# A change to a kernel

A Trainium2 kernel in Tile. Each change is traced through the code before it is run; then its result is given, and at the end why.

## The inputs

From the reference program:

~~~python
D_MODEL = 1024
BATCH = 1
SEQ = 2048
DEPTH = 1
CHUNK = 64
Q_BLOCK = 128
ROPE_THETA = 500000.0
ROPE_FRACTION = 4
LN_EPS = 1e-5
A_HEADS = 8
A_HEAD_DIM = 64
A_WIDTH = A_HEADS * A_HEAD_DIM
IDX_HEADS = 8
IDX_DIM = 32
TOPK_MAX = 256
B_HEADS = 4
B_HEAD_DIM = 64
B_WIDTH = B_HEADS * 2 * B_HEAD_DIM
MEM_LEN = 256
C_HEADS = 4
C_HEAD_DIM = 128
C_WIDTH = C_HEADS * C_HEAD_DIM
N_BRANCH = 3
DEEPNORM_ALPHA = (2.0 * DEPTH) ** 0.25
DEEPNORM_BETA = (8.0 * DEPTH) ** -0.25
IN_SPLITS = (
    A_HEADS * A_HEAD_DIM,
    A_HEAD_DIM,
    A_HEAD_DIM,
    A_WIDTH,
    IDX_HEADS * IDX_DIM,
    IDX_DIM,
    IDX_HEADS,
    B_WIDTH,
    B_WIDTH,
    B_WIDTH,
    B_WIDTH,
    C_WIDTH,
    C_WIDTH,
    N_BRANCH * D_MODEL,
)
VALUE_SPLITS = (2, 9)
IN_WIDTH = sum(IN_SPLITS)
kernel_name = 'hybrid_dsa_diffattn_memxattn_deepnorm'
_drawn_inputs = setup_inputs
def setup_inputs(seed: int = 0) -> dict:
    key = jax.random.key(seed)
    ks = jax.random.split(key, 16)
    f32 = jnp.float32
    x = jax.random.normal(ks[0], (BATCH, SEQ, D_MODEL), f32)
    mem = jax.random.normal(ks[1], (BATCH, MEM_LEN, D_MODEL), f32)
    ln_in_g = 1.0 + 0.02 * jax.random.normal(ks[2], (D_MODEL,), f32)
    ln_in_b = 0.02 * jax.random.normal(ks[3], (D_MODEL,), f32)
    col_scale = jnp.concatenate([jnp.full((s,), DEEPNORM_BETA if i in VALUE_SPLITS else 1.0, f32)
                                 for i, s in enumerate(IN_SPLITS)])
    w_in = jax.random.normal(ks[4], (DEPTH, D_MODEL, IN_WIDTH), f32) * (D_MODEL ** -0.5) * col_scale
    kv_scale = jnp.concatenate([jnp.ones((C_WIDTH,), f32), jnp.full((C_WIDTH,), DEEPNORM_BETA, f32)])
    w_mem_kv = jax.random.normal(ks[5], (DEPTH, D_MODEL, 2 * C_WIDTH), f32) * (D_MODEL ** -0.5) * kv_scale
    diff_lambda = 0.1 * jax.random.normal(ks[6], (DEPTH, 4, B_HEAD_DIM), f32)
    diff_norm_g = 1.0 + 0.02 * jax.random.normal(ks[7], (DEPTH, 2 * B_HEAD_DIM), f32)
    w_proj_a = jax.random.normal(ks[8], (DEPTH, A_WIDTH, D_MODEL), f32) * (A_WIDTH ** -0.5) * DEEPNORM_BETA
    w_proj_b = jax.random.normal(ks[9], (DEPTH, B_WIDTH, D_MODEL), f32) * (B_WIDTH ** -0.5) * DEEPNORM_BETA
    w_proj_c = jax.random.normal(ks[10], (DEPTH, C_WIDTH, D_MODEL), f32) * (C_WIDTH ** -0.5) * DEEPNORM_BETA
    w_out = jax.random.normal(ks[11], (DEPTH, D_MODEL, D_MODEL), f32) * (D_MODEL ** -0.5) * DEEPNORM_BETA
    ln_g = 1.0 + 0.02 * jax.random.normal(ks[12], (DEPTH, D_MODEL), f32)
    ln_b = 0.02 * jax.random.normal(ks[13], (DEPTH, D_MODEL), f32)
    return {'x': x, 'mem': mem, 'ln_in_g': ln_in_g, 'ln_in_b': ln_in_b, 'w_in': w_in,
            'w_mem_kv': w_mem_kv, 'diff_lambda': diff_lambda, 'diff_norm_g': diff_norm_g,
            'w_proj_a': w_proj_a, 'w_proj_b': w_proj_b, 'w_proj_c': w_proj_c, 'w_out': w_out,
            'ln_g': ln_g, 'ln_b': ln_b}
def setup_inputs(seed=0):
    import zlib
    import numpy as np
    out = dict(_drawn_inputs(seed))
    spreads = {}
    factors = {'mem': 8.0,
     'ln_in_g': 2.759,
     'w_mem_kv': 8.0,
     'diff_lambda': 15.645,
     'diff_norm_g': 64.0,
     'w_proj_a': 8.0,
     'w_proj_c': 8.0,
     'ln_g': 8.346,
     'ln_b': 7.941}
    for name, (base, spread) in spreads.items():
        noise = np.random.default_rng([zlib.crc32(name.encode()), seed]).standard_normal(out[name].shape)
        drawn = base * np.exp(spread * noise) if base else spread * noise
        out[name] = __import__('jax').numpy.asarray(drawn.astype(out[name].dtype))
    for name, factor in factors.items():
        out[name] = (out[name] * factor).astype(out[name].dtype)
    return out
~~~

## The kernel

This version passes the check below. Parts that the changes do not touch are left out, as marked.

~~~python
import math
from contextlib import ExitStack
import concourse.bass as bass
import concourse.tile as tile
from concourse import mybir
from concourse._compat import with_exitstack
from concourse.masks import make_identity
F32 = mybir.dt.float32
F32R = mybir.dt.float32r
BF16 = mybir.dt.bfloat16
F16 = mybir.dt.float16
I32 = mybir.dt.int32
# ... lines 13 to 15 left out
PSUM = bass.MemoryType.PSUM
DRAM = bass.MemoryType.DRAM
S = 2048
D = 1024
NB = S // 128
NP = NB // 2
NQ = NB // 4
KT = D // 128
# ... lines 24 to 26 left out
LAM_INIT = 0.8 - 0.6 * math.exp(0.0)
NEG = -1e30
LOW = -3e38
LAM_MAX = 1e24
PB = 4
EC = 1024
GV = 3
AHEAD = 1
EARLY = 4
WO = (1, 1)
# ... lines 37 to 42 stand in the diff
C_IQ, C_IK, C_IW = 1152, 1408, 1440
C_BQ, C_BK, C_BV, C_BG = 1448, 1960, 2472, 2984
C_CQ, C_CG, C_MG = 3496, 4008, 4520
IN_W = 7592
W_AI = 424
@with_exitstack
def tile_layer(ctx, tc, x, mem, ln_in_g, ln_in_b, w_in, w_mem_kv, diff_lambda, diff_norm_g,
               w_proj_a, w_proj_b, w_proj_c, w_out, ln_g, ln_b, rope, out):
    nc = tc.nc
    V, A, G, PE, SP = nc.vector, nc.scalar, nc.gpsimd, nc.tensor, nc.sync
    def rows(ap1d, n):
        return bass.AP(tensor=ap1d.tensor, offset=ap1d.offset, ap=[[0, 128], [1, n]])
    def split(H, L, src, eh, el):
        if eh is G:
            G.tensor_scalar(H, src, 1.0, 1.0, op0=ALU.mult, op1=ALU.mult)
        elif eh is A:
            A.copy(H, src)
        else:
            V.tensor_copy(H, src)
        el.tensor_tensor(L, src, H.bitcast(F32), op=ALU.subtract)
    def mm3(ps, lH, lL, rH, rL, start, stop):
        PE.matmul(ps, lH, rH, start=start, stop=False)
        PE.matmul(ps, lH, rL, start=False, stop=False)
        PE.matmul(ps, lL, rH, start=False, stop=stop)
# ... lines 67 to 69 left out
    ht_d = [dram(f"ht_d{b}", [128, KT, 128]) for b in range(8)]
    h_d = [dram(f"h_d{b}", [128, D]) for b in range(NB)]
    qa_d = [[dram(f"qa_d{j}_{p}", [2, 256, 256]) for p in range(NP)] for j in range(2)]
    qi_d = [[dram(f"qi_d{j}_{p}", [2, 128, 256]) for p in range(NP)] for j in range(2)]
    ka_d = dram("ka_d", [128, S])
    va_d = dram("va_d", [128, NB, 128])
    ki_d = dram("ki_d", [128, S])
    iw_d = dram("iw_d", [128, NB, 8])
    bias_d = [dram(f"bias_d{b}", [128, (b + 1) * 128], BF16) for b in range(NB)]
    qb_d = [[dram(f"qb_d{j}_{p}", [2, 256, 256]) for p in range(NP)] for j in range(2)]
    kb_d = [[dram(f"kb_d{j}_{q}", [2, 256, 512]) for q in range(NQ)] for j in range(2)]
    vb_d = [[dram(f"vb_d{j}_{p}", [2, 128, 2, 256]) for p in range(NP)] for j in range(2)]
# ... lines 82 to 84 left out
    sg_d = [[dram(f"sg_d{r}_{q}", [128, 4, 512]) for q in range(NQ)] for r in range(3)]
    tm_d = [[dram(f"tm_d{r}_{q}", [128, KT, 512]) for q in range(NQ)] for r in range(3)]
    oa_d = [dram(f"oa_d{b}", [128, 512]) for b in range(NB)]
    ob_d = [dram(f"ob_d{b}", [128, 512]) for b in range(NB)]
    mg_d = [dram(f"mg_d{p}", [128, KT, 256]) for p in range(NP)]
    const = ctx.enter_context(tc.tile_pool(name="const", bufs=1))
    idf = const.tile([128, 128], F32, name="idf")
    make_identity(nc, idf)
    idr = const.tile([128, 128], F32R, name="idr")
    V.tensor_copy(idr, idf)
    diag = const.tile([128, 128], F32, name="diag")
    V.memset(diag, 0.0)
    V.memset(diag[0:64, 64:128], NEG)
    mhalf = const.tile([128, 1], F32, name="mhalf")
    V.memset(mhalf, -0.5)
    def rstd_of(pool, dst, var, mul):
        G.tensor_scalar(dst, var, mul, EPS, op0=ALU.mult, op1=ALU.add)
        G.tensor_tensor(dst, dst, mhalf, op=ALU.pow)
    def norm_stats(pool, src, n=2):
        st = pool.tile([128, 4, 6], F32, name="st")[:, :n]
        for i in range(n):
            V.bn_stats(st[:, i], src[:, D // n * i:D // n * (i + 1)])
        mv = pool.tile([128, 2], F32, name="mv")
        V.bn_aggr(mv, st)
        rs = pool.tile([128, 1], F32, name="rs")
        rstd_of(pool, rs, mv[:, 1:2], 1.0)
        return mv[:, 0:1], rs
    def rope_apply(pool, view, nh, half, c0, p):
        w = 2 * half
        r = rp[:, 2 * p:2 * p + 2]
        ct = r[:, :, None, c0:c0 + w].to_broadcast([128, 2, nh, w])
        sn = r[:, :, None, c0 + w:c0 + w + half].to_broadcast([128, 2, nh, half])
        sp = r[:, :, None, c0 + w + half:c0 + 2 * w].to_broadcast([128, 2, nh, half])
        t = pool.tile([128, 2, nh, w], F32, name="rt", tag="rt", bufs=2)
        last_rope[0] = G.tensor_tensor(t[:, :, :, :half], view[:, :, :, half:w], sn, op=ALU.mult).ins
        G.tensor_tensor(t[:, :, :, half:w], view[:, :, :, :half], sp, op=ALU.mult)
        G.tensor_tensor(view[:, :, :, :w], view[:, :, :, :w], ct, op=ALU.mult)
        G.tensor_tensor(view[:, :, :, :w], view[:, :, :, :w], t, op=ALU.add)
    def w_view(w, r0, nk, c0, n):
        return bass.AP(tensor=w.tensor, offset=w.offset + r0 * w.shape[-1] + c0,
                       ap=[[w.shape[-1], 128], [128 * w.shape[-1], nk], [1, n]])
    def pool(name, bufs, space=None, side="left"):
        kw = {} if space is None else {"space": space}
        return tc.alloc_tile_pool(name=name, bufs=bufs, side=side, reuse_waits="tile", **kw)
    hTp = pool("hTp", 1)
    H4 = hTp.tile([128, 2, 2, KT, 512], F32R, name="H4")
# ... lines 131 to 133 left out
    def hT_of(b):
        return H4[:, b // 4 % 2, :, :, 128 * (b % 4):128 * (b % 4 + 1)]
# ... lines 136 to 138 left out
    dqs = pool("dqs", 2, PSUM)
# ... lines 140 to 143 left out
    rp = dp.tile([128, NB, 48], F32, name="rp", bufs=1)
# ... lines 145 to 151 left out
    def part_hT(h, xt, i, bank, t0):
        psp, tag, nb = bank
        ps = psp.tile([128, 4, 128], F32, name="psT", tag=tag, bufs=nb)
        for c in range(4):
            PE.transpose(ps[:, c], xt[:, c * 128:(c + 1) * 128], idf)
# ... lines 157 to 160 left out
    def prologue(b, banks):
        xt = xin[b]
        mu, rs = norm_stats(p1, xt)
        if b < 8:
            nb = p1.tile([128, 1], F32, name="nb")
            G.tensor_scalar(nb, mu, rs, -1.0, op0=ALU.mult, op1=ALU.mult)
            A.activation(xt, xt, AF.Identity, bias=nb, scale=rs)
        else:
            V.tensor_scalar(xt, xt, mu, rs, op0=ALU.subtract, op1=ALU.mult)
        (V if b < GV else G).tensor_tensor(xt, xt, gin, op=ALU.mult)
        V.tensor_tensor(xt, xt, bin_, op=ALU.add)
        SP.dma_start(h_d[b], xt)
        to_hT(hT_of(b), xt, banks)
    def save_hT(b):
        xt = p1.tile([128, KT, 128], F32, name="xt")
        h = hT_of(b).bitcast(F32)
        G.tensor_tensor(xt, h[:, 0], h[:, 1], op=ALU.add)
        SP.dma_start(ht_d[b], xt)
    def reload(b):
        xt = p1.tile([128, KT, 128], F32, name="xt")
        SP.dma_start(xt, ht_d[b])
        h = hT_of(b)
        split(h[:, 0], h[:, 1], xt, A, V)
    def heads_out(o, groups, stores):
# ... lines 185 to 189 left out
        else:
            pt = dqs.tile([128, n, 2, 128], F32, name="dpt", bufs=1)
        for u, (c0, cn) in enumerate(groups):
            for i in range(2):
                PE.transpose(pt[:cn, u, i], o[:, i, c0:c0 + cn], idf)
        for u0, u1 in ((0, 2),) if groups[-1][1] == 128 else ((0, n - 1), (n - 1, n)):
            cn = groups[u0][1]
            with tc.high_priority():
                split(e[:cn, 0, u0:u1], e[:cn, 1, u0:u1], pt[:cn, u0:u1], A, V)
        ef = e.bitcast(F32)
        for dst, src in stores(ef):
            SP.dma_start(dst, src)
    def load_win(cols, eh=G, el=G, rpool=None):
        w = dw.tile([128, 2, KT, 256], F32R, name="w")
        n = sum(c for _, c in cols)
        for i in range(2):
            if rpool is None:
                raw = dw.tile([128, 4, 256], F32, name="wr", bufs=1)
            else:
                raw = rpool.tile([128, 4, 256], F32, name="wr")
            o0 = 0
            for c0, cn in cols:
                SP.dma_start(raw[:, :, o0:o0 + cn], w_view(w_in, i * 512, 4, c0, cn))
                o0 += cn
            split(w[:, 0, 4 * i:4 * i + 4, :n], w[:, 1, 4 * i:4 * i + 4, :n], raw[:, :, :n], eh, el)
        return w
    def dense(kind, half, cols, idx, w=None):
# ... lines 217 to 232 stand in the diff
                h = hT_of(2 * p + i)
                for k in range(KT):
# ... lines 235 to 240 stand in the diff
            if half == 0 and i:
                w = xw.tile([128, 2, 4, W_AI], F32R, name="w1", bufs=1)
            else:
                w = dw.tile([128, 2, KT, 256], F32R, name="w")
                w = w.rearrange("p a k c -> p (a k c)")[:, :8 * W_AI].rearrange("p (a k c) -> p a k c", a=2, k=4)
            W.append(w)
            for c0, cols in ((0, [(C_AK, 128), (C_IQ, 128)]), (256, [(C_IQ + 128, W_AI - 256)])):
                n = sum(c for _, c in cols)
                raw = dw.tile([128, 4, 256], F32, name="wr", bufs=1)
# ... lines 250 to 253 left out
                split(w[:, 0, :, c0:c0 + n], w[:, 1, :, c0:c0 + n], raw[:, :, :n], A if half == 0 else G, G)
        for p in range(4 * half, 4 * half + 4):
            ps = [dqs.tile([128, 512], F32, name="dps") for _ in range(2)]
            for a in range(2):
                for i in range(2):
                    h = hT_of(2 * p + i)
                    for k in range(4):
                        kk = 4 * a + k
                        mm3(ps[i][:, :W_AI], h[:, 0, kk], h[:, 1, kk], W[a][:, 0, k], W[a][:, 1, k], kk == 0, kk == KT - 1)
            with tc.high_priority():
                o = [dw.tile([128, 2, 256], F32, name="do", bufs=3) for _ in range(2)]
                with tc.high_priority():
# ... lines 266 to 270 left out
    def emit_gate(kind, idx, g, q, ps):
        if kind == "cq":
            for a in range(2):
                o = dw.tile([128, 512], F32R, name="do", bufs=3)
                if a == 0:
                    A.copy(o, ps)
                    H = o
                else:
                    V.tensor_tensor(o, ps, H.bitcast(F32), op=ALU.subtract)
                SP.dma_start(cq_d[q][:, 2 * idx + g, a], o.bitcast(F32))
            return
        r, j = idx
        o = dw.tile([128, 512], F32, name="do", bufs=3)
        A.activation(o, ps, AF.Tanh, scale=0.5)
        if kind == "sg":
            V.scalar_tensor_tensor(o, o, 1.0, ps, op0=ALU.add, op1=ALU.mult)
        SP.dma_start((sg_d if kind == "sg" else tm_d)[r][q][:, 2 * j + g], o)
    def emit(kind, idx, p, ps, n, o=None):
        if kind != "bv" and o is None:
            o = dw.tile([128, 2, 256], F32, name="do", bufs=3)
        if kind == "bv":
            v = dp.tile([128, 2, 2, 2, 128], F32R, name="de", bufs=4)
            with tc.high_priority():
# ... lines 294 to 296 left out
            SP.dma_start(vb_d[idx][p].rearrange("h p i e -> p h (i e)"),
                         v.bitcast(F32).rearrange("p h i a d -> p h (i a d)"))
            return
        if ps is not None:
            with tc.high_priority():
                A.copy(o[:, :, :n], ps[:, :, :n])
        tok = slice(256 * p, 256 * p + 256)
        if kind in ("aq", "bq", "bk"):
            v = o.rearrange("p i (h d) -> p i h d", d=64)
            rope_apply(dp, v, 4, 8, 0, p)
            if kind == "bk":
                dst = kb_d[idx][p // 2][:, :, 256 * (p % 2):256 * (p % 2) + 256]
            else:
                dst = {"aq": qa_d, "bq": qb_d}[kind][idx][p]
            heads_out(o, [(0, 128), (128, 128)],
                      lambda e: [(dst.rearrange("a (u p) t -> p (a u) t", u=2), e.rearrange("p a u i t -> p (a u) (i t)"))])
        elif kind == "ai0":
# ... lines 314 to 324 left out
        else:
# ... lines 326 to 331 left out
            iwt = dp.tile([128, 2, 8], F32, name="iwt")
            V.tensor_scalar(iwt, o[:, :, 160:168], 1.0 / 16.0, None, op0=ALU.mult)
            SP.dma_start(iw_d[:, 2 * p:2 * p + 2], iwt)
    def dense_ai(half):
        for j in range(2):
            dense("aq", half, [(C_AQ + 256 * j, 256)], j, W0 if half == 0 and j == 0 else None)
        early[0] = False
        dense_ai01(half)
    def dense_b(half):
# ... lines 341 to 355 stand in the diff
        for t in range(2):
            for i in range(2):
                xt = dw.tile([128, 512], F32, name="do", bufs=3)
                SP.dma_start(xt, mem[t * 128:(t + 1) * 128, 512 * i:512 * (i + 1)])
                part_hT(hm[0], xt, i, (dqs, "dpt", 1), 128 * t)
    def dense_mem(j):
        w = dw.tile([128, 2, KT, 256], F32R, name="w")
        for i in range(2):
            raw = dw.tile([128, 4, 256], F32, name="wr", bufs=1)
            SP.dma_start(raw, w_view(w_mem_kv, i * 512, 4, 256 * j, 256))
            split(w[:, 0, 4 * i:4 * i + 4], w[:, 1, 4 * i:4 * i + 4], raw, G, G)
        ps = dqs.tile([128, 2, 256], F32, name="dps")
        for i in range(2):
            c = slice(i * 128, (i + 1) * 128)
            if j < 2:
                for k in range(KT):
                    mm3(ps[:, i], w[:, 0, k, c], w[:, 1, k, c], hm[0][:, 0, k], hm[0][:, 1, k], k == 0, k == KT - 1)
            else:
                for k in range(KT):
                    mm3(ps[:, i], hm[0][:, 0, k, c], hm[0][:, 1, k, c], w[:, 0, k], w[:, 1, k], k == 0, k == KT - 1)
        for i in range(2):
            o = dw.tile([128, 2, 256], F32R, name="do", bufs=3)
            if j < 2:
                split(o[:, 0], o[:, 1], ps[:, i], A, V)
                SP.dma_start(mk_d[:, 2 * j + i], o.bitcast(F32))
            else:
                h0 = 2 * (j - 2)
                ov = o.rearrange("p a (h d) -> p (a h d)", d=128).rearrange("p (h a d) -> p h a d", h=2, a=2)
                pv = ps[:, i].rearrange("p (h d) -> p h d", d=128)
                split(ov[:, :, 0], ov[:, :, 1], pv, A, V)
                SP.dma_start(mv_d[:, i, h0:h0 + 2].rearrange("p h a d -> p (h a d)"),
                             o.bitcast(F32).rearrange("p a c -> p (a c)"))
    for b in range(1, 8):
        load_x(b, xp)
        if b == 1:
            SP.dma_start(gin, rows(ln_in_g, D))
            SP.dma_start(bin_, rows(ln_in_b, D))
            W0 = load_win([(C_AQ, 256)], A, G, xw)
# ... lines 394 to 404 left out
    def load_ki(half):
        for p in range(4 * half, 4 * half + 4):
# ... lines 407 to 412 left out
    def topk_group(blocks):
# ... lines 414 to 417 left out
        for b in sorted(blocks, reverse=True):
            L = (b + 1) * 128
            cost = {0: (L * 1.04 + 130), 1: L * 0.833 + 280}
# ... lines 421 to 423 left out
        sall = tk.tile([128, sum(b + 1 for b in blocks) * 128], F32, name="sall")
        off = 0
        for b in blocks:
            L = (b + 1) * 128
            s = sc[b] = sall[:, off:off + L]
            off += L
            QI = []
            for j in range(2):
                qi = tk.tile([128, 4, 128], F32R, name="qi", bufs=3)
                src = qi_d[j][b // 2][:, :, (b % 2) * 128:(b % 2 + 1) * 128].rearrange("a (h d) t -> a d h t", h=4)
                for r in range(4):
                    SP.dma_start(qi.bitcast(F32)[32 * r:32 * r + 32], src[r // 2])
# ... lines 436 to 439 left out
            for h in range(8):
                for c0 in range(0, L, 512):
                    cn = min(512, L - c0)
                    ps = tq.tile([128, 512], F32, name="ips")
                    for e0 in range(0, cn, 256):
                        en = min(256, cn - e0)
                        PE.matmul(ps[:, e0:e0 + en], QI[h // 4][:, h % 4], KI[(c0 + e0) // 256][:, :en], start=True, stop=True)
# ... lines 447 to 450 left out
                    A.activation(r[:, :cn], ps[:, :cn], AF.Relu)
                    if h == 0:
                        V.tensor_scalar(s[:, c0:c0 + cn], r[:, :cn], iw[:, h:h + 1], None, op0=ALU.mult)
                    else:
                        V.scalar_tensor_tensor(s[:, c0:c0 + cn], r[:, :cn], iw[:, h:h + 1], s[:, c0:c0 + cn],
                                               op0=ALU.mult, op1=ALU.add)
            V.memset(s[0:64, L - 64:L], LOW)
# ... lines 458 to 462 left out
        for i, b in enumerate(blocks):
# ... lines 464 to 468 left out
        ja = tk.tile([128, S], BF16, name="ja", tag="ir", bufs=3)
        jd = tk.tile([128, S], BF16, name="jd", tag="ir", bufs=3)
        pf = tk.tile([128, S], F16, name="pf", tag="ir", bufs=3)
# ... lines 472 to 475 left out
        def count(i, b, t, op, dst):
            L = (b + 1) * 128
            V.tensor_scalar(jd[:, :L], sc[b], t.bitcast(F32)[:, i:i + 1], None, op0=op, op1=ALU.add,
                            accum_out=dst[:, i:i + 1])
        V.memset(thr, 0)
        for p in range(31, -1, -1):
# ... lines 482 to 486 left out
            for i, b in enumerate(blocks):
                L = (b + 1) * 128
                if on_act[b]:
                    A.activation(ja[:, :L], sc[b], AF.Sign, bias=thr.bitcast(F32)[:, i:i + 1], scale=-1.0,
# ... lines 491 to 493 left out
            V.tensor_tensor(bit, cnt, lim, op=ALU.is_le)
# ... lines 495 to 498 left out
        V.tensor_scalar(low, pre, 0xFFFF, None, op0=ALU.bitwise_and)
        V.tensor_scalar(low, low, 1, None, op0=ALU.add)
        V.tensor_scalar(car, low, 16, None, op0=ALU.logical_shift_right)
        V.tensor_scalar(low, low, 0xFFFF, None, op0=ALU.bitwise_and)
        V.tensor_scalar(cand, pre, 16, 0xFFFF, op0=ALU.logical_shift_right, op1=ALU.bitwise_and)
        V.tensor_tensor(cand, cand, car, op=ALU.add)
        V.tensor_scalar(cand, cand, 16, None, op0=ALU.logical_shift_left)
        V.tensor_tensor(cand, cand, low, op=ALU.bitwise_or)
        to_float(thr, cand)
        V.memset(cnt, 0.0)
        for i, b in enumerate(blocks):
# ... lines 510 to 512 left out
        V.tensor_tensor(bit, cnt, lim, op=ALU.is_ge)
# ... lines 514 to 517 left out
        for i, b in enumerate(blocks):
            L = (b + 1) * 128
            t = tf.bitcast(F32)[:, i:i + 1]
            e, g, m = ja[:, :L], jd[:, :L], pf.bitcast(BF16)[:, :L]
            G.tensor_scalar(e, sc[b], t, None, op0=ALU.is_equal)
            count(i, b, tf, ALU.is_gt, cnt)
            V.tensor_scalar(need[:, i:i + 1], cnt[:, i:i + 1], -1.0, float(TOPK), op0=ALU.mult, op1=ALU.add)
            V.tensor_tensor_scan(pf[:, :L], ones.to_broadcast([128, L]), e, 0.0, op0=ALU.mult, op1=ALU.add)
            V.scalar_tensor_tensor(e, pf[:, :L], need[:, i:i + 1], e, op0=ALU.is_le, op1=ALU.mult)
            V.tensor_tensor(e, e, g, op=ALU.add)
            V.tensor_scalar(m, e, -NEG, NEG, op0=ALU.mult, op1=ALU.add)
            SP.dma_start(bias_d[b], m)
    load_ki(0)
    topk_group(list(range(2, 8)))
    with tc.issue_after(rope0):
        for b in range(8):
            save_hT(b)
    dense_b(0)
    for b in range(8, NB):
        load_x(b, p1)
        with tc.high_priority():
            prologue(b, [(tq, "ips", 4)])
    dense_ai(1)
    load_ki(1)
    topk_group([8, 9, 10, 11])
    topk_group([12, 13, 14, 15])
# ... lines 544 to 552 stand in the diff
    V.tensor_tensor(dlp, dl[:, :, 0, :], dl[:, :, 1, :], op=ALU.mult)
    ds2 = const.tile([128, 2], F32, name="ds2")
    V.tensor_reduce(ds2, dlp, axis=AX.X, op=ALU.add)
    de = const.tile([128, 2], F32, name="de")
    V.tensor_scalar(ds2, ds2, 87.0, None, op0=ALU.min)
    A.activation(de, ds2, AF.Exp)
    nlam = const.tile([128, 1], F32, name="nlam")
    V.tensor_tensor(nlam, de[:, 1:2], de[:, 0:1], op=ALU.subtract)
    V.tensor_scalar(nlam, nlam, -LAM_INIT, None, op0=ALU.add)
    V.tensor_scalar(nlam, nlam, LAM_MAX, -LAM_MAX, op0=ALU.min, op1=ALU.max)
    dp.release()
    dq2.release()
# ... lines 565 to 575 stand in the diff
            PE.matmul(ps[:, :cn], q[0], k, start=True, stop=False)
            PE.matmul(ps[:, :cn], q[1], k, start=False, stop=True)
            if bias is not None:
                V.tensor_tensor_reduce(P[:, c0:c0 + cn], ps[:, :cn], bias[:, c0:c0 + cn], scale=-0.125, scalar=-LOW,
                                       op0=ALU.add, op1=ALU.min, accum_out=mx[:, col, nch:nch + 1])
                nch += 1
            else:
                last = c0 + cn == L
                n0 = cn - 128 if last else cn
                if n0:
                    V.tensor_scalar(P[:, c0:c0 + n0], ps[:, :n0], -0.125, None, op0=ALU.mult, op1=ALU.min,
                                    accum_out=mx[:, col, nch:nch + 1])
                    nch += 1
                if last:
# ... lines 590 to 650 stand in the diff
                for i in range(kn):
# ... lines 652 to 677 stand in the diff
    aps = pool("aps", 1, PSUM, "right")
    KA = apl.tile([128, S], F32R, name="KA2", bufs=1)
    SP.dma_start(KA.bitcast(F32), ka_d)
    VA = apl.tile([128, NB, 128], F32R, name="VA2", bufs=1)
    SP.dma_start(VA.bitcast(F32), va_d)
    def attn_a(b):
        L = (b + 1) * 128
        Q = []
        for j in range(2):
            q = apl.tile([128, 4, 2, 128], F32R, name="aq")
            Q.append(q)
            for a in range(2):
                src = qa_d[j][b // 2][a].rearrange("(c d) t -> d c t", d=64)[:, :, (b % 2) * 128:(b % 2 + 1) * 128]
                for d in range(2):
                    SP.dma_start(q.bitcast(F32)[d * 64:(d + 1) * 64, :, a], src)
        bias = None
        if b >= 2:
            bias = apl.tile([128, S], BF16, name="bias", bufs=1)
            SP.dma_start(bias[:, :L], bias_d[b])
        ne = -(-L // EC)
        sm = apl.tile([128, 8, ne], F32, name="asm")
        ss = apl.tile([128, 8], F32, name="ass")
        o = apl.tile([128, 8, 64], F32, name="ao", bufs=1)
        rc = apl.tile([128, 8], F32, name="arc")
        for h4 in range(2):
            os = apl.tile([128, 4, 128], F32, name="os")
            for h2 in range(2):
                mx = apl.tile([128, 2, 6], F32, name="amx")
                nm = apl.tile([128, 2], F32, name="anm")
                P = []
                for e in range(2):
                    hd = 4 * h4 + 2 * h2 + e
                    p = apl.tile([128, S], F32, name="AP", bufs=4)
                    P.append(p)
                    nch = attn_logits((Q[h4][:, hd % 4, 0], Q[h4][:, hd % 4, 1]), lambda c0, cn: KA[:, c0:c0 + cn], b, p, mx, e, bias)
                    V.tensor_reduce(nm[:, e:e + 1], mx[:, e, :nch], axis=AX.X, op=ALU.min)
                    for i, c0 in enumerate(range(0, L, EC)):
                        c1 = min(L, c0 + EC)
                        A.activation(p[:, c0:c1], p[:, c0:c1], AF.Exp, bias=nm[:, e:e + 1], scale=-1.0,
                                     accum_out=sm[:, hd, i:i + 1])
                o_ps = aps.tile([128, 2, 128], F32, name="aops", tag="ao")
                for k0 in range(0, b + 1, 2):
                    kn = min(2, b + 1 - k0)
                    pt = aps.tile([128, 2, 2, 128], F32, name="apt", bufs=2)
                    for i in range(kn):
                        for e in range(2):
                            PE.transpose(pt[:, i, e], P[e][:, (k0 + i) * 128:(k0 + i + 1) * 128], idf)
                    pr = apl.tile([128, 2, 2, 2, 128], F32R, name="apr", bufs=APR)
                    split(pr[:, 0, :kn], pr[:, 1, :kn], pt[:, :kn], A, V)
                    for i in range(kn):
                        for a in range(2):
                            PE.matmul(o_ps.rearrange("p a d -> p (a d)"), VA[:, k0 + i],
                                      pr[:, a, i].rearrange("p e q -> p (e q)"),
                                      start=(k0 + i == 0 and a == 0), stop=(k0 + i == b and a == 1))
                A.copy(os[:, 2 * h2:2 * h2 + 2], o_ps)
            ot = aps.tile([128, 4, 2, 64], F32, name="ot", tag="ao")
            for e in range(4):
                PE.transpose(ot[:, e].rearrange("p a d -> p (a d)"), os[:, e], idf)
            V.tensor_reduce(ss[:, 4 * h4:4 * h4 + 4], sm[:, 4 * h4:4 * h4 + 4], axis=AX.X, op=ALU.add)
            V.reciprocal(rc[:, 4 * h4:4 * h4 + 4], ss[:, 4 * h4:4 * h4 + 4])
            oo = o[:, 4 * h4:4 * h4 + 4]
            V.tensor_reduce(oo, ot.rearrange("p h a d -> p h d a"), axis=AX.X, op=ALU.add)
            V.tensor_tensor(oo, oo, rc[:, 4 * h4:4 * h4 + 4, None].to_broadcast([128, 4, 64]), op=ALU.mult)
# ... lines 741 to 753 stand in the diff
    yp = pool("yp", 2)
    yw = pool("yw", YT)
    yq = pool("yq", 1, PSUM)
    def load_w(dst, raws, rname, w, k0, rbufs=None):
        out = []
        for k in range(4):
            t = dst[:, k]
            for n in range(2):
                c = slice(512 * n, 512 * n + 512)
                raw = raws.tile([128, 512], F32, name=rname, bufs=rbufs)
                SP.dma_start(raw, w_view(w, (k0 + k) * 128, 1, 512 * n, 512)[:, 0])
                split(t[:, 0, c], t[:, 1, c], raw, A, V)
            out.append(t)
        return out
    def gated(pool, psp, pname, o, s, r, b, oT):
        t = slice(128 * (b % 2), 128 * (b % 2) + 128)
        SP.dma_start(s, sg_d[r][b // 4][:, :, 128 * (b % 4):128 * (b % 4) + 128])
        ps = psp.tile([128, 4, 128], F32, name=pname, bufs=2 if pname == "cps" else 1)
# ... lines 772 to 778 stand in the diff
        y = psp.tile([128, 2, 256], F32, name="yps", bufs=bufs)
        for i in range(2):
            c = slice(256 * u + 128 * i, 256 * u + 128 * i + 128)
            for k in range(4):
                mm3(y[:, i], w[k][:, 0, c], w[k][:, 1, c], oT[:, 0, k], oT[:, 1, k], k == 0, k == 3)
        with tc.high_priority():
            V.scalar_tensor_tensor(t, t, 1.0, y, op0=ALU.add, op1=ALU.mult)
    HW = H4.rearrange("p q a k t -> p q (a k t)").rearrange("p q (k a c) -> p q k a c", k=4, a=2)
    wb = load_w(HW[:, 0], yw, "yt", w_proj_b, 0)
# ... lines 788 to 793 left out
    def attn_c(b, oT):
        t0 = 128 * (b % 2)
        tok = slice(t0, t0 + 128)
        s = yp.tile([128, 4, 128], F32, name="ys")
        tok4 = slice(128 * (b % 4), 128 * (b % 4) + 128)
        SP.dma_start(s, sg_d[2][b // 4][:, :, tok4])
        mx = yp.tile([128, 4], F32, name="cmx")
        sm = yp.tile([128, 4], F32, name="csm")
        rc = yp.tile([128, 4], F32, name="crc")
        for g in range(2):
# ... lines 804 to 806 left out
            for e in range(2):
                h = 2 * g + e
                mm3(ps[:, e], cqT[:, e, 0], cqT[:, e, 1], mkT[:, h, 0], mkT[:, h, 1], True, True)
            V.tensor_reduce(mx[:, 2 * g:2 * g + 2], ps, axis=AX.X, op=ALU.max)
            V.tensor_scalar(mx[:, 2 * g:2 * g + 2], mx[:, 2 * g:2 * g + 2], -CS, None, op0=ALU.mult)
            P = yp.tile([128, 2, 256], F32, name="cP")
            for e in range(2):
                h = 2 * g + e
                A.activation(P[:, e], ps[:, e], AF.Exp, bias=mx[:, h:h + 1], scale=CS, accum_out=sm[:, h:h + 1])
            V.reciprocal(rc[:, 2 * g:2 * g + 2], sm[:, 2 * g:2 * g + 2])
            V.tensor_scalar(rc[:, 2 * g:2 * g + 2], rc[:, 2 * g:2 * g + 2], 0.5, None, op0=ALU.mult)
            for e in range(2):
                h = 2 * g + e
                G.tensor_scalar(P[:, e], P[:, e], rc[:, h:h + 1], None, op0=ALU.mult)
            pt = yq.tile([128, 2, 2, 128], F32, name="cps", bufs=2)
            for e in range(2):
                for t in range(2):
                    PE.transpose(pt[:, e, t], P[:, e, t * 128:(t + 1) * 128], idf)
            pr = yp.tile([128, 2, 2, 2, 128], F32R, name="cpr", bufs=1)
            split(pr[:, :, :, 0], pr[:, :, :, 1], pt, A, V)
            po = yq.tile([128, 2, 2, 128], F32, name="cps", bufs=2)
            for e in range(2):
                h = 2 * g + e
                for t in range(2):
                    PE.matmul(po[:, e].rearrange("p a d -> p (a d)"), mv[:, t, h, 0],
                              pr[:, e, t].rearrange("p a d -> p (a d)"), start=(t == 0), stop=False)
                    PE.matmul(po[:, e, 0], mv[:, t, h, 1], pr[:, e, t, 0], start=False, stop=(t == 1))
# ... lines 834 to 836 left out
            G.tensor_tensor(oo, oo, s[:, 2 * g:2 * g + 2], op=ALU.mult)
# ... lines 838 to 847 left out
    for p in range(NP):
# ... lines 849 to 857 left out
        for u in range(4):
            G.tensor_tensor(T[u], T[u], T[4 + u], op=ALU.add)
# ... lines 860 to 879 left out
    def accs(ap, bufs):
        return [ap.tile([128, 2, 256], F32, name="facc", bufs=bufs) for _ in range(4)]
# ... lines 882 to 897 left out
    SP.dma_start(gln, rows(ln_g, D))
    bln = fp.tile([128, D], F32, name="bln", bufs=1)
    SP.dma_start(bln, rows(ln_b, D))
    MT = {}
    def ready(p):
# ... lines 903 to 910 left out
        MT[p] = fp.tile([128, 2, KT, 256], F32R, name="fmT", bufs=AHEAD + 1)
        for u in range(4):
            H, L = (MT[p][:, a, 2 * u:2 * u + 2] for a in range(2))
            A.activation(H, acc[u], AF.Copy, scale=0.5)
            V.scalar_tensor_tensor(L, acc[u], 0.5, H.bitcast(F32), op0=ALU.mult, op1=ALU.subtract)
    def stage2(b):
# ... lines 917 to 919 left out
        nz = 4 if b == NB - 1 else 2
        for n in range(nz):
            c = slice(n * (D // nz), (n + 1) * (D // nz))
            z = fq.tile([128, 512], F32, name="fz")[:, :D // nz]
            for k in range(KT):
                mm3(z, mT[:, 0, k], mT[:, 1, k], wo[k][:, 0, c], wo[k][:, 1, c], k == 0, k == KT - 1)
            V.scalar_tensor_tensor(hh[:, c], hh[:, c], ALPHA, z, op0=ALU.mult, op1=ALU.add)
        mu, rs = norm_stats(fp, hh, nz)
        if b < NB - 1:
            V.tensor_scalar(hh, hh, mu, rs, op0=ALU.subtract, op1=ALU.mult)
            G.tensor_tensor(hh, hh, gln, op=ALU.mult)
# ... lines 931 to 933 left out
        for c in (slice(0, 512), slice(512, 1024)):
# ... lines 935 to 952 left out
def _rope_table():
# ... lines 954 to 957 left out
    for r in (16, 8):
        half = r // 2
# ... lines 960 to 991 left out
~~~

## The check

Each version is built for the chip and then run in the instruction-level simulator with its race detector on. The run must end, and the outputs must be finite and agree with the reference within bounds. A version can fail by a data race, a semaphore race, a deadlock, NaN or inf, wrong values, a read of memory that it has not written, or a refusal by the build. The simulator fills memory that was never written with NaN and refuses most reads of bytes that still belong to an earlier tile. Tile gives a tile its slot at its first write; tiles of one tag take their slots in the order in which the code first writes them, while other ready work may be reordered; a deadlock over slots is found when the kernel is built. The race detector takes semaphore waits and drains, with what follows from them, as order. Queue order serves between TensorE's matmuls and transposes, except in the row-tile case below; on another engine it does not order a compute instruction's write after an earlier compute instruction's read, whatever the distance. It also counts as data races, when nothing orders them, two engines on one PSUM bank and 32-partition quadrant, reads included; two matmuls from different row tiles of one tiling mode into one bank and quadrant; and two Pool instructions in which different Q7 cores both read or both write the same 16 partitions, the cores being counted from each operand's start partition. A wait on an engine's compute instruction covers its earlier compute instructions. Most reads of SBUF or PSUM bytes last written under another tensor's name are refused, padding included.

## Change 1, to the kernel above

~~~diff
--- before.py
+++ after.py
@@ -37,6 +37,8 @@
 YT = 8
 YO = 1
 APR = 2
+GB = (1, 11)
+FILL = (2.4, 0.14)
 SQ_SCALE = 2.0 ** -80
 SQ_LIM = 3.4028234663852886e38 * SQ_SCALE
 C_AQ, C_AK, C_AV, C_AG = 0, 512, 576, 640
@@ -217,16 +219,6 @@
         n = sum(c for _, c in cols)
         if w is None:
             w = load_win(cols, A if early[0] else G)
-        if kind in ("cq", "sg", "tm"):
-            for q in range(2 * half, 2 * half + 2):
-                for g in range(2):
-                    c = slice(g * 128, (g + 1) * 128)
-                    ps = dqs.tile([128, 512], F32, name="dps")
-                    for k in range(KT):
-                        mm3(ps, w[:, 0, k, c], w[:, 1, k, c], H4[:, q % 2, 0, k], H4[:, q % 2, 1, k], k == 0, k == KT - 1)
-                    with tc.high_priority():
-                        emit_gate(kind, idx, g, q, ps)
-            return
         for p in range(4 * half, 4 * half + 4):
             ps = dqs.tile([128, 2, 256], F32, name="dps")
             for i in range(2):
@@ -235,6 +227,18 @@
                     mm3(ps[:, i, :n], h[:, 0, k], h[:, 1, k], w[:, 0, k, :n], w[:, 1, k, :n], k == 0, k == KT - 1)
             with tc.high_priority():
                 emit(kind, idx, p, ps, n)
+    def gate_steps(kind, half, c0, idx):
+        w = load_win([(c0, 256)])
+        for q in range(2 * half, 2 * half + 2):
+            for g in range(2):
+                c = slice(g * 128, (g + 1) * 128)
+                ps = dqs.tile([128, 512], F32, name="dps")
+                for k in range(KT):
+                    mm3(ps, w[:, 0, k, c], w[:, 1, k, c], H4[:, q % 2, 0, k], H4[:, q % 2, 1, k], k == 0, k == KT - 1)
+                    if k == KT - 1:
+                        with tc.high_priority():
+                            emit_gate(kind, idx, g, q, ps)
+                    yield 0.69
     def dense_ai01(half):
         W = []
         for i in range(2):
@@ -341,15 +345,18 @@
         for kind, c0 in (("bk", C_BK), ("bv", C_BV), ("bq", C_BQ)):
             for j in range(2):
                 dense(kind, half, [(c0 + 256 * j, 256)], j)
-    def dense_g(half, between=()):
-        jobs = [("cq", C_CQ + 256 * j, j) for j in range(2)]
-        jobs += [("sg", c0 + 256 * j, (r, j)) for r, c0 in ((1, C_BG), (2, C_CG), (0, C_AG)) for j in range(2)]
-        jobs += [("tm", C_MG + 1024 * r + 256 * j, (r, j)) for r in (1, 2, 0) for j in range(4)]
+    JOBS = [("cq", C_CQ + 256 * j, j) for j in range(2)]
+    JOBS += [("sg", c0 + 256 * j, (r, j)) for r, c0 in ((1, C_BG), (2, C_CG), (0, C_AG)) for j in range(2)]
+    JOBS += [("tm", C_MG + 1024 * r + 256 * j, (r, j)) for r in (1, 2, 0) for j in range(4)]
+    def gates(half, jobs, between=()):
         between = list(between)
         for i, (kind, c0, idx) in enumerate(jobs):
-            dense(kind, half, [(c0, 256)], idx)
-            if between and i % 3 == 1:
+            yield from gate_steps(kind, half, c0, idx)
+            if between and i % 2 == 0:
                 between.pop(0)()
+    def run(steps):
+        for _ in steps:
+            pass
     hm = []
     def mem_setup():
         hm.append(mp.tile([128, 2, KT, 256], F32R, name="hm"))
@@ -544,9 +551,9 @@
     tq.release()
     tk.release()
     dense_b(1)
-    g08 = const.tile([128, 128], F32, name="g08")
-    SP.dma_start(g08, rows(diff_norm_g, 128))
-    V.tensor_scalar(g08, g08, 1.0 - LAM_INIT, None, op0=ALU.mult)
+    gnb = const.tile([128, 1], F32, name="gnb")
+    SP.dma_start(gnb, diff_norm_g.rearrange("(p o) -> p o", o=1))
+    V.tensor_scalar(gnb, gnb, 0.5 * (1.0 - LAM_INIT), None, op0=ALU.mult)
     dl = p1.tile([128, 2, 2, 64], F32, name="dl", bufs=1)
     SP.dma_start(dl.rearrange("p a b c -> p (a b c)"), rows(diff_lambda, 256))
     dlp = p1.tile([128, 2, 64], F32, name="dlp", bufs=1)
@@ -565,11 +572,10 @@
     bp = pool("bp", 2, side="right")
     lgp = pool("lgp", 2, PSUM, "right")
     bs = pool("bs", 1, PSUM, "right")
-    def attn_logits(q, kt, b, P, mx, col, bias):
+    def attn_logits(q, kt, b, P, mx, col, bias, gap=None):
         L = (b + 1) * 128
         nch = 0
-        c0 = 0
-        while c0 < L:
+        for c0 in (range(0, L, 512) if gap is None else range((L - 1) // 512 * 512, -1, -512)):
             cn = min(512, L - c0)
             ps = lgp.tile([128, 512], F32, name="lg")
             k = kt(c0, cn)
@@ -590,61 +596,70 @@
                     V.tensor_tensor_reduce(P[:, L - 128:L], ps[:, n0:cn], diag, scale=-0.125, scalar=-LOW,
                                            op0=ALU.add, op1=ALU.min, accum_out=mx[:, col, nch:nch + 1])
                     nch += 1
-            c0 += cn
+            if gap is not None:
+                gap()
         return nch
     KG, VG = {}, {}
-    for hd in range(4):
-        def granule(g):
-            kg = bp.tile([128, 2, 512], F32R, name="kg", bufs=4)
-            vg = bp.tile([128, 4, 256], F32R, name="vg", bufs=4)
-            for i in range(2):
-                p = 2 * g + i
-                c = 2 * (hd % 2)
-                SP.dma_start(kg.bitcast(F32)[64 * i:64 * i + 64],
-                             kb_d[hd // 2][g][i].rearrange("(c d) t -> d c t", d=64)[:, c:c + 2])
-                SP.dma_start(vg.bitcast(F32)[:, 2 * i:2 * i + 2], vb_d[hd // 2][p][hd % 2])
-            KG[hd, g], VG[hd, g] = kg, vg
-        Q = {}
-        def load_q(p):
-            qp = Q[p] = bp.tile([128, 2, 2, 256], F32R, name="bq")
-            for a in range(2):
-                c = 2 * (hd % 2)
-                src = qb_d[hd // 2][p][a].rearrange("(c d) t -> d c t", d=64)[:, c:c + 2]
-                for d in range(2):
-                    SP.dma_start(qp.bitcast(F32)[d * 64:(d + 1) * 64, :, a], src)
-        order = list(range(NB - 1, -1, -1) if hd % 2 else range(NB))
-        load_q(order[0] // 2)
-        for g in (range(3, -1, -1) if hd % 2 else range(4)):
-            granule(g)
-        for b in order:
+    def load_k(hd, g):
+        kg = KG[hd, g] = bp.tile([128, 2, 512], F32R, name="kg", bufs=4)
+        c = 2 * (hd % 2)
+        for i in range(2):
+            SP.dma_start(kg.bitcast(F32)[64 * i:64 * i + 64],
+                         kb_d[hd // 2][g][i].rearrange("(c d) t -> d c t", d=64)[:, c:c + 2])
+    def load_v(hd, g):
+        vg = VG[hd, g] = bp.tile([128, 4, 256], F32R, name="vg", bufs=4)
+        for i in range(2):
+            SP.dma_start(vg.bitcast(F32)[:, 2 * i:2 * i + 2], vb_d[hd // 2][2 * g + i][hd % 2])
+    Q = {}
+    def load_q(hd, p):
+        qp = Q[hd, p] = bp.tile([128, 2, 2, 256], F32R, name="bq")
+        for a in range(2):
+            c = 2 * (hd % 2)
+            src = qb_d[hd // 2][p][a].rearrange("(c d) t -> d c t", d=64)[:, c:c + 2]
+            for d in range(2):
+                SP.dma_start(qp.bitcast(F32)[d * 64:(d + 1) * 64, :, a], src)
+    class unit_b:
+        def __init__(self, hd, b):
+            self.hd, self.b = hd, b
+            self.slots = 1 if b < 8 else 2
+        def logits(self, gap):
+            hd, b = self.hd, self.b
             L = (b + 1) * 128
-            if b // 2 not in Q:
-                load_q(b // 2)
-            q = Q[b // 2][:, :, :, (b % 2) * 128:(b % 2 + 1) * 128]
+            if (hd, b // 2) not in Q:
+                load_q(hd, b // 2)
+            q = Q[hd, b // 2][:, :, :, (b % 2) * 128:(b % 2 + 1) * 128]
             mx = bp.tile([128, 2, 6], F32, name="mx")
             nm = bp.tile([128, 2], F32, name="nm")
-            sm = bp.tile([128, 2], F32, name="sm")
-            P = []
+            sm = bp.tile([128, 2], F32, name="sm", bufs=4)
+            if b < 8:
+                both = bp.tile([128, 2, 1024], F32, name="P", bufs=PB)
+            P = self.P = []
             for c in range(2):
-                if b < 8 and c == 1:
-                    p = both[:, 1]
-                elif b < 8:
-                    both = bp.tile([128, 2, 1024], F32, name="P", bufs=PB)
-                    p = both[:, 0]
-                else:
-                    p = bp.tile([128, S], F32, name="P", bufs=PB)
+                p = both[:, c] if b < 8 else bp.tile([128, S], F32, name="P", bufs=PB)
                 P.append(p)
                 nch = attn_logits((q[:, c, 0], q[:, c, 1]),
-                                  lambda c0, cn: KG[hd, c0 // 512][:, c, :cn], b, p, mx, c, None)
+                                  lambda c0, cn: KG[hd, c0 // 512][:, c, :cn], b, p, mx, c, None, gap)
                 V.tensor_reduce(nm[:, c:c + 1], mx[:, c, :nch], axis=AX.X, op=ALU.min)
                 A.activation(p[:, :L], p[:, :L], AF.Exp, bias=nm[:, c:c + 1], scale=-1.0,
                              accum_out=sm[:, c:c + 1])
-            rc = bp.tile([128, 2], F32, name="rc")
+            if b % 4 == 0 and hd < 3:
+                load_k(hd + 1, b // 4)
+            rc = self.rc = bp.tile([128, 2], F32, name="rc", bufs=4)
             V.reciprocal(rc, sm)
             cf = bp.tile([128, 1], F32, name="cf")
             V.scalar_tensor_tensor(cf, sm[:, 0:1], rc[:, 1:2], nlam, op0=ALU.mult, op1=ALU.mult)
             V.scalar_tensor_tensor(P[0][:, :L], P[1][:, :L], cf, P[0][:, :L], op0=ALU.mult, op1=ALU.add)
+        def values(self, gap):
+            hd, b = self.hd, self.b
+            P = self.P
             o_ps = bs.tile([128, 2, 128], F32, name="ops")
+            def av(k0, kn, pr):
+                for i in range(kn):
+                    v = VG[hd, (k0 + i) // 4][:, (k0 + i) % 4]
+                    for a in range(2):
+                        PE.matmul(o_ps.rearrange("p a d -> p (a d)"), pr[:, a, i], v,
+                                  start=(k0 + i == 0 and a == 0), stop=(k0 + i == b and a == 1))
+            before = None
             for k0 in range(0, b + 1, 4):
                 kn = min(4, b + 1 - k0)
                 pt = bs.tile([128, 4, 128], F32, name="pt", bufs=2)
@@ -652,26 +667,60 @@
                     PE.transpose(pt[:, i], P[0][:, (k0 + i) * 128:(k0 + i + 1) * 128], idf)
                 pr = bp.tile([128, 2, 4, 128], F32R, name="pr")
                 split(pr[:, 0, :kn], pr[:, 1, :kn], pt[:, :kn], A, V)
-                for i in range(kn):
-                    v = VG[hd, (k0 + i) // 4][:, (k0 + i) % 4]
-                    for a in range(2):
-                        PE.matmul(o_ps.rearrange("p a d -> p (a d)"), pr[:, a, i], v,
-                                  start=(k0 + i == 0 and a == 0), stop=(k0 + i == b and a == 1))
+                if before is not None:
+                    av(*before)
+                before = (k0, kn, pr)
+                gap()
+            av(*before)
+            if b % 4 == 0 and hd < 3:
+                load_v(hd + 1, b // 4)
             oh = bp.tile([128, 128], F32, name="oh")
             A.copy(oh, o_ps[:, 1])
             o = bp.tile([128, 128], F32, name="o")
             V.tensor_tensor(o, o_ps[:, 0], oh, op=ALU.add)
-            V.tensor_scalar(o, o, rc[:, 0:1], None, op0=ALU.mult)
             ss = bp.tile([128, 1], F32, name="ss")
             V.scalar_tensor_tensor(oh, o, SQ_SCALE, o, op0=ALU.mult, op1=ALU.mult, accum_out=ss)
             rs = bp.tile([128, 1], F32, name="rsb")
             kp = bp.tile([128, 1], F32, name="kp")
+            rc = self.rc[:, 0:1]
+            G.tensor_scalar(ss, ss, rc, rc, op0=ALU.mult, op1=ALU.mult)
             G.tensor_scalar(rs, ss, SQ_LIM, 1.0 / (128.0 * SQ_SCALE), op0=ALU.min, op1=ALU.mult)
             rstd_of(bp, rs, rs, 1.0)
-            V.tensor_scalar(kp, ss, SQ_LIM, None, op0=ALU.is_le)
+            G.tensor_scalar(kp, ss, SQ_LIM, rc, op0=ALU.is_le, op1=ALU.mult)
             G.tensor_tensor(rs, rs, kp, op=ALU.mult)
-            V.scalar_tensor_tensor(o, o, rs, g08, op0=ALU.mult, op1=ALU.mult)
+            G.tensor_scalar(o, o, rs, None, op0=ALU.mult)
             SP.dma_start(ob_d[b][:, hd * 128:(hd + 1) * 128], o)
+    run(gates(1, JOBS))
+    for b in range(8):
+        with tc.high_priority():
+            reload(b)
+    run(gates(0, JOBS[:GB[0]]))
+    fill = gates(0, JOBS[GB[0]:GB[0] + GB[1]])
+    owed = [0.0]
+    def pump(us):
+        owed[0] += us
+        while owed[0] > 0:
+            t = next(fill, None)
+            if t is None:
+                return
+            owed[0] -= t
+    for g in range(3, -1, -1):
+        load_k(0, g)
+        load_v(0, g)
+    units = [unit_b(hd, b) for hd in range(4) for b in range(NB - 1, -1, -1)]
+    with tc.manual_schedule(engines={PE.engine}):
+        ahead = 0
+        for i, u in enumerate(units):
+            while ahead < len(units) and (ahead <= i or (ahead <= i + 2 and sum(x.slots for x in units[i:ahead + 1]) <= PB)):
+                x = units[ahead]
+                n = x.b // 4 + 1
+                share = FILL[0] + FILL[1] * (x.b + 1)
+                x.logits(lambda: pump(0.5 * share / (2 * n)))
+                ahead += 1
+            n = u.b // 4 + 1
+            share = FILL[0] + FILL[1] * (u.b + 1)
+            pump(0.2 * share)
+            u.values(lambda: pump(0.3 * share / n))
     bs.release()
     bp.release()
     apl = pool("apl", 2, side="right")
@@ -741,13 +790,10 @@
         SP.dma_start(oa_d[b], o.rearrange("p h d -> p (h d)"))
     for b in [7, 0, 6, 1, 5, 2, 4, 3, 8, 9, 10, 11, 12, 13, 14, 15]:
         attn_a(b)
-    dense_g(1)
-    for b in range(8):
-        with tc.high_priority():
-            reload(b)
+    run(fill)
     p1.release()
     mp = pool("mp", 1)
-    dense_g(0, [mem_setup] + [(lambda j=j: dense_mem(j)) for j in range(4)])
+    run(gates(0, JOBS[GB[0] + GB[1]:], [mem_setup] + [(lambda j=j: dense_mem(j)) for j in range(4)]))
     mp.release()
     dqs.release()
     dw.release()
@@ -772,7 +818,7 @@
         for c in range(4):
             PE.transpose(ps[:, c], o[:, c * 128:(c + 1) * 128], idf)
         with tc.high_priority():
-            V.scalar_tensor_tensor(s, ps, 0.5, s, op0=ALU.mult, op1=ALU.mult)
+            V.scalar_tensor_tensor(s, ps, gnb if r == 1 else 0.5, s, op0=ALU.mult, op1=ALU.mult)
             A.copy(oT[:, 0, :, t], s)
             G.tensor_tensor(oT[:, 1, :, t], s, oT[:, 0, :, t].bitcast(F32), op=ALU.subtract)
     def branch(psp, w, oT, u, t, bufs):
~~~

### Trace

1. Hunks in order.
   - Constants `GB = (1, 11)` and `FILL` are added.
   - `dense` loses its gate branch. `gate_steps` becomes a generator over tags `w`, `wr`, `dps` and `do`.
   - `dense_g` becomes `JOBS`, `gates` and `run`, with the condition `i % 2 == 0` in place of `i % 3 == 1`.
   - `g08` [128,128] becomes `gnb` [128,1].
   - `attn_logits` gets `gap` and may walk its chunks downwards.
   - The branch B loop becomes `load_k`, `load_v`, `load_q` and `unit_b`, touching tags `kg`, `vg`, `bq`, `P`, `sm`, `rc`, `pr`, `pt` and `ops`. The norm now works on the unscaled `o`.
   - The half-1 gates and `reload` move ahead of attention B. Attention B runs under `manual_schedule` for PE.
   - The tail runs `run(fill)`, then the last jobs with `between`.
   - `gated` multiplies by `gnb` when `r == 1`.

2. Gate generator. Each job covers q in two values and g in two, with KT = 8 steps each, so 32 yields. `emit_gate` is issued at `k == KT - 1`, before the yield, so no context stays open across a yield. `dps` has two banks, and each is read by `emit_gate` before a third is written in code order. `emit_gate` takes tiles only from `dw`, so the earlier `dp.release()` does not touch it.

3. PSUM total: `dqs` holds `dps` x2 and `dpt` x1, `lgp` holds 2, and `bs` holds `pt` x2 and `ops` x1. The sum is 3 + 2 + 3 = 8 banks, as before the change. The new SBUF tiles are a few [128,2] buffers while `g08` goes away, so growth is small.

4. Does `run(gates(1, JOBS))` find the right H4? `hT_of(b)` selects `b // 4 % 2`. Blocks 8 to 15 were written by `prologue` before `dense_ai(1)`, and nothing rewrites H4 until `reload`. For half 1, q = 2, 3 gives `q % 2` = 0, 1, which are those blocks. `reload(b)` for b < 8 then overwrites, and Tile orders it after the readers because it tracks write-after-read on tiles. `p1` is still alive, and `ht_d` was stored by `save_hT`. The data is right.

5. `gnb`. In `gated`, `ps[:, c]` is the transpose of columns c*128 to c*128+127, so the partition is the index inside head c. A per-partition gain `0.5 * (1 - LAM_INIT) * g[p]` equals the old 0.5 times `g08`. Its use as a [128,1] fp32 scalar on VectorE is legal, and it is written before any reader. The rearrange `"(p o) -> p o"` needs a 1-D argument; the caller is not printed, though `rows` names its argument `ap1d`.

6. Norm algebra. Raw `o` is the old `o` divided by `rc`. `ss` starts as SQ_SCALE * sum(raw²), then is multiplied by rc twice, which gives the old `ss`. `kp` is (ss <= SQ_LIM) * rc, so `rs * kp` carries one factor of rc, and `o * rs` matches the old value before the gain. Range: |nlam| <= 1e24 and sm <= 2048 with values near 10 give about 2e28. Squared and scaled by 2^-80 that is about 3e32, and 128 terms stay below 3.4e38. It does not overflow.

7. Downward chunks, b = 15: c0 = 1536, 1024, 512, 0. The first has `last` true, n0 = 384, and writes two columns; the rest write one each, so nch = 5 <= 6. For b = 0: c0 = 0, cn = 128, n0 = 0, one column. For b = 12, c0 = 1536 has cn = 128, giving 1 + 3 = 4. Only `[:nch]` is reduced. No unwritten column is read.

8. Can the P slots deadlock under a fixed PE order? For i = 0 (b = 15, 2 slots), ahead goes 0, then 1 (sum 4), and 2 would give 6, so it stops. Then `values` releases unit 0 before unit 2 is issued. With b < 8 at one slot, at most three units are live, so 3 slots. At the 0-to-15 turn of a head, 1 + 2 = 3 fits and 1 + 2 + 2 does not. `rc` has bufs=4 for at most three live units. `sm` is finished inside `logits`.

9. K and V reloads. Granule g of K is read by every b >= 4g, and b descends, so its last reader is b = 4g; `load_k(hd + 1, b // 4)` follows that unit's logits. `load_v` follows `values` of b = 4g in the same way. Four buffers rotate in the order 3, 2, 1, 0, and all four new K granules exist before the next head's b = 15. In `values`, `pr` of trip k+1 needs the slot of trip k-1, whose `av` was already issued at trip k. The deferral stays within two buffers.

10. Job accounting. JOBS has 2 (`cq`) + 3*2 = 6 (`sg`) + 3*4 = 12 (`tm`), so 20. `JOBS[:1]` runs first, `JOBS[1:12]` is `fill` and is exhausted by `run(fill)`, and `JOBS[12:]` has 8 entries. No gate job is lost.

11. Are all entries of `between` called? The list is `[mem_setup] + [(lambda j=j: dense_mem(j)) for j in range(4)]`, five entries. `if between and i % 2 == 0: between.pop(0)()` runs with i = 0..7:
    - i = 0 calls `mem_setup`
    - i = 2 calls `dense_mem(0)`
    - i = 4 calls `dense_mem(1)`
    - i = 6 calls `dense_mem(2)`
    - i = 7 is odd, and the loop ends

    `dense_mem(3)` is never called. Nothing after the loop in `gates` drains the list; `run` only iterates, and `mp.release()` follows. The old form had 20 jobs with `i % 3 == 1` at 1, 4, 7, 10, 13, 16, 19, seven chances for five entries.

12. What goes missing: for j = 3, `h0 = 2 * (j - 2)` is 2, and the store is `mv_d[:, i, h0:h0 + 2]` for both i. Hence heads 2 and 3 of `mv_d` are never written. `attn_c` reads `mv[:, t, h, 0]` and `mv[:, t, h, 1]` with h = 2, 3 when g = 1. The load into `mv` is among the left-out lines, but no other printed line stores those heads, and the `dense_mem` body is their sole producer. The bytes read are never-written DRAM scratch, filled with NaN.

13. Weighing. Slots, PSUM, H4 contents and the norm close. The missing fifth callback is certain on every schedule and independent of timing: the memory values of heads 2 and 3 would be read without having been written. NaN would be the content of those bytes, so a NaN report is the alternative label; the read itself comes first. The forecast is a read of unwritten memory.

Verdict before the run: it reads memory that it has not written, or goes out of bounds (chance of passing: 3 in 100).

### Result

The version produced NaN or inf.

~~~text
NonfiniteError: mv_d_174 has 131072 nan elements, 50%
~~~

## Trying a fix

Steps 11 and 12 found this. `mv_d` holds 128 * 2 * 4 * 2 * 128 = 262144 elements; heads 2 and 3 are 131072, the message's 50%. A repair can call whatever remains in `between` once the jobs end; `gates` owns that list and can do so for any job count.

~~~diff
--- before.py
+++ after.py
@@ -355,4 +355,6 @@
             if between and i % 2 == 0:
                 between.pop(0)()
+        for rest in between:
+            rest()
     def run(steps):
         for _ in steps:
~~~

`run` exhausts the generator, so `dense_mem(3)` now runs after the eighth job and before `mp.release()`, and both stores for heads 2 and 3 are issued. It uses the same `w`, `wr`, `dps` and `do` slots as `dense_mem(2)`, so space is unchanged; the other generators have an empty list. The remaining risk is a fault in the later part, such as `gnb` in `gated`, or a race that the NaN hid. Chance of passing: 86 in 100.

The patched version passed the check.

The run confirms that the dropped callback was the fault and that the later part, `gnb` in `gated` included, agrees with the reference; the patched version was not run on a chip. The patch cures the fault: it adds the missing work, not an order, and keeps the whole change. `dense_mem(3)` now follows the last gate job instead of standing between two jobs. Draining after the jobs is one repair and not the only one: a pop condition that holds at least five times over the eight jobs would also call every entry. The extents behind 262144 rest partly on the left-out declaration of `mv_d`.

## Why change 1 failed

The rule comes from the code: a list popped inside a loop is emptied only if the pop condition holds at least as often as the list has entries, or something drains the rest. Before the change 20 jobs gave seven chances to pop for five entries; that count alone protected `dense_mem(3)`. A chip would be harmed too, since nothing printed computes or stores those heads there either.

The trace in hindsight. Steps 11 and 12 decided it, and they hold. Step 13 is false in its forecast, and the verdict with it, that the check would report a read of unwritten memory before NaN: the check reported the NaN contents, which the step had kept as the alternative label. The result and the pass after the patch settle the doubt over other producers of those heads. Step 12 leaned on left-out lines for the load into `mv`, step 5 on the unprinted caller, and step 3, whose three PSUM pools are printed, on no left-out line keeping another PSUM pool open; its bank total did not decide the case. The patched version's pass supports the closures on slots, the norm and H4 for the simulator.

To carry over. When a change splits a job list and hands side callbacks to one part, count how often the pop condition holds over that part against the number of callbacks, and check whether anything drains the remainder.
